# A change to a kernel

A Trainium2 kernel in raw Bass. Each change is traced through the code before it is run; then its result is given, and at the end why.

## The inputs

From the reference program:

~~~python
D_MODEL = 1024
BATCH = 1
SEQ = 256
DEPTH = 2
MEM_LEN = 256
N_EVEN = (DEPTH + 1) // 2
N_ODD = DEPTH // 2
EPS = 1e-6
NEG_BIG = -1e30
TINY = 1e-30
HGRN_HEADS = 4
HGRN_DK = 128
HGRN_DV = 128
HGRN_WIDTH = HGRN_HEADS * HGRN_DK
HGRN_CHUNK = 64
CONV_CH = D_MODEL - HGRN_WIDTH
CONV_WIDTH = 31
EVEN_IN = 4 * HGRN_WIDTH + 2 * CONV_CH
DA_HEADS = 8
DA_HEAD_DIM = 64
DA_VDIM = 2 * DA_HEAD_DIM
ODD_IN = 3 * DA_HEADS * 2 * DA_HEAD_DIM
Q_BLOCK = 128
REL_BUCKETS = 32
REL_MAX_DIST = 128
XA_HEADS = 4
XA_HEAD_DIM = D_MODEL // XA_HEADS
N_GROUPS = 4
EXPERTS_PER_GROUP = 4
N_EXPERTS = N_GROUPS * EXPERTS_PER_GROUP
TOP_K = 2
EXPERT_FF = 512
kernel_name = "hybrid_hgrn2_conv_diffattn_hmoe"
_drawn_inputs = setup_inputs
def setup_inputs(seed: int = 0) -> dict:
    key = jax.random.key(seed)
    ks = iter(jax.random.split(key, 40))
    nrm = lambda shape, scale: jax.random.normal(next(ks), shape, jnp.float32) * scale
    gain = lambda shape: 1.0 + nrm(shape, 0.05)
    D = D_MODEL
    return {
        "x": nrm((BATCH, SEQ, D), 1.0),
        "mem": nrm((BATCH, MEM_LEN, D), 1.0),
        "rel_bias": nrm((REL_BUCKETS, DA_HEADS), 0.5),
        "mem_norm_g": gain((D,)),
        "final_norm_g": gain((D,)),
        "hgrn_lb": nrm((N_EVEN, HGRN_WIDTH), 0.5),
        "norm_mix_g": gain((DEPTH, D)),
        "norm_xattn_g": gain((DEPTH, D)),
        "norm_ffn_g": gain((DEPTH, D)),
        "even_w_in": nrm((N_EVEN, D, EVEN_IN), D ** -0.5),
        "even_w_out": nrm((N_EVEN, HGRN_HEADS * HGRN_DV + CONV_CH, D), (HGRN_HEADS * HGRN_DV + CONV_CH) ** -0.5),
        "hgrn_norm_g": gain((N_EVEN, HGRN_DV)),
        "conv_dw": nrm((N_EVEN, CONV_WIDTH, CONV_CH), CONV_WIDTH ** -0.5),
        "conv_db": nrm((N_EVEN, CONV_CH), 0.02),
        "conv_ln_g": gain((N_EVEN, CONV_CH)),
        "conv_ln_b": nrm((N_EVEN, CONV_CH), 0.02),
        "odd_w_qkv": nrm((N_ODD, D, ODD_IN), D ** -0.5),
        "odd_w_out": nrm((N_ODD, DA_HEADS * DA_VDIM, D), (DA_HEADS * DA_VDIM) ** -0.5),
        "lam_q1": nrm((N_ODD, DA_HEAD_DIM), 0.1),
        "lam_k1": nrm((N_ODD, DA_HEAD_DIM), 0.1),
        "lam_q2": nrm((N_ODD, DA_HEAD_DIM), 0.1),
        "lam_k2": nrm((N_ODD, DA_HEAD_DIM), 0.1),
        "subln_g": gain((N_ODD, DA_VDIM)),
        "xa_wq": nrm((DEPTH, D, D), D ** -0.5),
        "xa_wkv": nrm((DEPTH, D, 2 * D), D ** -0.5),
        "xa_wo": nrm((DEPTH, D, D), D ** -0.5),
        "moe_w_grp": nrm((DEPTH, D, N_GROUPS), D ** -0.5),
        "moe_b_grp": nrm((DEPTH, N_GROUPS), 0.01),
        "moe_w_exp": nrm((DEPTH, D, N_EXPERTS), D ** -0.5),
        "moe_b_exp": nrm((DEPTH, N_EXPERTS), 0.01),
        "moe_w1": nrm((DEPTH, N_EXPERTS, D, EXPERT_FF), D ** -0.5),
        "moe_w3": nrm((DEPTH, N_EXPERTS, D, EXPERT_FF), D ** -0.5),
        "moe_w2": nrm((DEPTH, N_EXPERTS, EXPERT_FF, D), EXPERT_FF ** -0.5),
    }
def setup_inputs(seed=0):
    import zlib
    import numpy as np
    out = dict(_drawn_inputs(seed))
    spreads = {}
    factors = {'moe_b_grp': 3.312, 'moe_b_exp': 8.0}
    for name, (base, spread) in spreads.items():
        noise = np.random.default_rng([zlib.crc32(name.encode()), seed]).standard_normal(out[name].shape)
        drawn = base * np.exp(spread * noise) if base else spread * noise
        out[name] = __import__('jax').numpy.asarray(drawn.astype(out[name].dtype))
    for name, factor in factors.items():
        out[name] = (out[name] * factor).astype(out[name].dtype)
    return out
~~~

## The kernel

This version passes the check below. Parts that the changes do not touch are left out, as marked.

~~~python
import math
from contextlib import ExitStack
import numpy as np
import concourse.bass as bass
# ... lines 5 to 10 stand in the diff
P = 128
D, S, M = 1024, 256, 256
KD = D // P
TB = S // P
DEPTH = 2
EPS = 1e-6
# ... lines 17 to 22 stand in the diff
FF = 512
CONVW = 31
PAD = CONVW - 1
HH = 4
DH = 8
# ... lines 28 to 30 left out
RELS = 32
LEVELS = 7
LN_SPLIT = 2.0 ** 60
N_MIX0, N_MEM, N_XA0, N_FFN0, N_MIX1, N_XA1, N_FFN1, N_FINAL = range(8)
DVE_UNITS = (10, 11, 14, 15)
R_DB, R_LNG, R_LNB, R_HG, R_SUB, R_LB = 0, 4, 8, 12, 13, 14
ROWS = 18
NR = NG + NE
O_GAINS = 5 * P + NE
O_VECS = O_GAINS + 7 * KD
O_RBIAS = O_VECS + ROWS
# ... lines 42 to 45 left out
def t5_onehot():
    rel = 2 * P - 1 - np.arange(BW)
    n = np.maximum(rel, 0)
    half = RELS // 2
# ... lines 50 to 71 left out
class Own:
    def __init__(self, eng):
        self.eng, self.base, self.n, self.last = eng, {}, {}, None
    def value(self, sem):
        return self.base.get(sem.name, 0) + self.n.get(sem.name, 0)
    def inc(self, ins, sem):
        self.n[sem.name] = self.n.get(sem.name, 0) + 1
        ins.then_inc(sem, 1)
        self.last = (sem, self.value(sem))
    def wait(self, back=0):
        self.eng.wait_ge(self.last[0], self.last[1] - back)
# ... lines 83 to 88 left out
            assert self.n[s.name] == k, (s.name, self.n[s.name], k)
            self.base[s.name], self.n[s.name] = self.outer[s.name] + times * k, 0
# ... lines 91 to 98 stand in the diff
        x = sb("x", [P, TB, D])
        xs = sb("xs", [P, TB, D])
        hT = sb("hT", [P, KD, S])
        memT = sb("memT", [P, KD, M])
        kmem = sb("kmem", [P, KD, M])
        vmem = sb("vmem", [P, TB, D])
        AR = 13432
        arena = sb("arena", [P, AR])
# ... lines 107 to 110 left out
        ps = ctx.enter_context(nc.psum_tensor("ps", [P, 8, 512], F32))
# ... lines 112 to 114 left out
        gains = small[:, O_GAINS:O_VECS].rearrange("p (n k) -> p n k", k=KD)
        vecs = small[:, O_VECS:O_RBIAS]
# ... lines 117 to 126 left out
        sub = st[:, 124:125]
# ... lines 128 to 131 left out
        def carve(at, shape):
            n = int(np.prod(shape))
            assert at + n <= AR, (at, n)
            v = arena[:, at:at + n]
            if len(shape) == 2:
                return v.rearrange("p (a b) -> p a b", b=shape[1])
# ... lines 138 to 143 stand in the diff
        qh = carve(3072, [1024])
        kh = carve(4096, [1024])
        vh = carve(5120, [TB, 512])
        gh = carve(6144, [TB, 512])
        upad = carve(7168, [HH, PAD + S])
        cacc = carve(8312, [HH, S])
        Ebuf = [carve(1024, [1024]), carve(0, [1024])]
        Qt = [carve(9336, [1024]), carve(10360, [1024])]
        Kt = [carve(11384, [1024]), carve(12408, [1024])]
        scanmask = xs[:, 0, :]
        lntmp = xs[:, 1, :]
        scoresT = xs[:, 0, :].rearrange("p (a b) -> p a b", b=P)
        crossT = carve(0, [HH, P])
# ... lines 157 to 162 stand in the diff
        onehot = early[0:RELS + 1, 256 + DH:]
        t5stage = carve(11384, [BW])[0:DH, :]
        qd = carve(0, [DH, S])
        kd = carve(2048, [DH, S])
        vd = carve(4096, [TB, D])
        biasd = carve(6144, [DH, 2 * P])
        biasrev = carve(4096, [DH, 2 * P])
        sD = [carve(8192, [2, 2, S]), carve(9216, [2, 2, S])]
# ... lines 171 to 179 stand in the diff
        pturn = [carve(1792, [S]), carve(2048, [S])]
        hturn = carve(2304, [S])
# ... lines 182 to 201 left out
        def bank(b):
            return ps[:, b, :]
        def pair(pj):
            b = 2 * (pj % 2)
# ... lines 206 to 218 stand in the diff
            expert_done y_out
# ... lines 220 to 232 stand in the diff
         expert_done, y_out,
         xp, xg, xh, xH, xsil, xhid, xT, xt, xY, xy, xdone, xstep) = (q[n] for n in names)
# ... lines 235 to 253 left out
        def slot(L, u):
            return (L * LAYER_UNITS + u) % SLOTS
        def arrival(L, u):
            return 16 * ((L * LAYER_UNITS + u) // SLOTS + 1)
# ... lines 258 to 261 left out
        def wait_read(eng, L, u):
            s_, v_ = read_count(L, u)
            eng.wait_ge(s_, v_)
        def wait_source(eng, n, blk):
            if n == N_MIX0:
                eng.wait_ge(x_in, 16)
            elif n == N_MEM:
                eng.wait_ge(mem_in, 16)
            elif n in (N_XA0, N_FFN0, N_XA1, N_FFN1):
                wait_read(eng, 0 if n in (N_XA0, N_FFN0) else 1, 11 if n in (N_XA0, N_XA1) else 15)
            else:
                eng.wait_ge(x_new, (2 if n == N_MIX1 else 4) - 1 + blk)
        def norm_buffers(n):
            if n == N_MEM:
                return kmem[:, :, :].rearrange("p a b -> p (a b)").rearrange("p (b d) -> p b d", b=TB), vmem, memT
            return x, xs, hT
# ... lines 278 to 283 stand in the diff
        def _(sp):
            sp.dma_start(x[:, :, :], a["x"][0].rearrange("(b p) d -> p b d", p=P)).then_inc(x_in, 16)
            sp.wait_ge(small_in, 16)
            for L in range(DEPTH):
                for u in range(PROJ):
                    if u >= SLOTS:
                        sp.wait_ge(proj_done, L * PROJ + u - SLOTS + 1)
# ... lines 291 to 294 left out
                    sp.dma_start(ring[:, s_, :].rearrange("p (k n) -> p k n", k=KD),
                                 proj_source(L, u)).then_inc(landed[s_], 16)
                def load_expert(e, j, r):
                    s_ = slot(L, PROJ + EU * j + r)
                    if r < 2:
                        w = a["moe_w1" if r == 0 else "moe_w3"][L]
                        sp.dma_start(ring[:, s_, :],
                                     w[bass.ds(e, 1), :, :].rearrange("e (p k) f -> p (e k f)", k=KD)
                                     ).then_inc(landed[s_], 16)
                    else:
                        w = a["moe_w2"][L]
                        sp.dma_start(ring[:, s_, :].rearrange("p (c n) -> p c n", c=2),
                                     w[bass.ds(e, 1), :, :].rearrange("e (c r m) d -> r (e c) (m d)", c=2, m=2)
                                     ).then_inc(landed[s_], 16)
                for j in range(2):
                    for r in range(EU):
                        sp.wait_ge(proj_done, L * PROJ + PROJ - SLOTS + EU * j + r + 1)
# ... lines 312 to 317 left out
            for b in range(TB):
                sp.wait_ge(y_out, b + 1)
                sp.dma_start(out[0].rearrange("(b p) d -> p b d", p=P)[:, b, :], xs[:, b, :]).then_inc(out_done, 16)
# ... lines 321 to 327 stand in the diff
            own = Own(act)
            act.dma_start(small[:, :], a["small"]).then_inc(small_in, 16)
            act.dma_start(early, a["early"]).then_inc(early_in, 16)
            act.wait_ge(small_in, 16)
            act.dma_start(norm_buffers(N_MEM)[0], a["mem"][0].rearrange("(b p) d -> p b d", p=P)).then_inc(mem_in, 16)
# ... lines 333 to 335 left out
            own.wait()
            act.dma_start(bias_dram.ap(), t5stage).then_inc(t5_stored, 16)
# ... lines 338 to 342 left out
            def norm(n):
                src, dst, _ = norm_buffers(n)
                wait_source(act, n, 0)
                own.inc(s.activation(dst[:, 0, :], src[:, 0, :], ACT.Square, accum_out=ss[:, 0:1]), sq_act)
                act.wait_ge(ms_ready, n + 1)
                own.inc(s.activation(rt, ms, ACT.Sqrt), rt_ready)
# ... lines 349 to 355 stand in the diff
                    own.inc(s.activation(norm_buffers(n)[2][:, k, :], bank(4 + k // 2)[:, (k % 2) * S:(k % 2 + 1) * S],
                                         ACT.Copy, scale=gains[:, n, k:k + 1]), hT_act)
            def read_unit(L, u, dst, func=ACT.Copy):
                act.wait_ge(proj_done, L * PROJ + u + 1)
                own.inc(s.activation(dst, pair(L * PROJ + u), func), proj_read_act)
            def read_unit_T(L, u, dst, func=ACT.Copy):
                act.wait_ge(proj_done, L * PROJ + u + 1)
                own.inc(s.activation(dst, pair(L * PROJ + u).rearrange("p a (f t) -> p (a f) t", f=2), func),
                        proj_read_act)
            def flat(v):
                return v.rearrange("p (a b) -> p a b", a=2)
            def mixer0():
# ... lines 368 to 386 stand in the diff
                read_unit_T(0, 7, kmem[:, 4:8, :])
                level_exp(6)
                read_unit(0, 8, vmem[:, :, 0:512])
                level_exp(7)
                read_unit(0, 9, vmem[:, :, 512:1024])
                level_exp(8)
                act.wait_ge(o_done, 1)
# ... lines 394 to 412 stand in the diff
                else:
                    read_unit(1, u, vmem[:, :, 512 * (u - 8):512 * (u - 7)])
            def mixer1():
# ... lines 416 to 428 stand in the diff
                    act.wait_ge(dat_done, j + 1)
# ... lines 430 to 433 left out
                for j in range(DH):
# ... lines 435 to 444 left out
                    if j >= 1:
# ... lines 446 to 461 stand in the diff
                    for j in range(2):
                        own.inc(s.activation(px[:, c, j, :], bank(4 + c)[:, j * M:(j + 1) * M], ACT.Exp,
                                             bias=xmx[:, 2 * c + j:2 * c + j + 1], scale=1.0 / 16,
                                             accum_out=xsum[:, 2 * c + j:2 * c + j + 1]), xexp_ready)
                for c in range(4):
                    i, hp = c // 2, c % 2
# ... lines 468 to 477 stand in the diff
                norm_T(N_FFN0 if L == 0 else N_FFN1)
# ... lines 479 to 484 left out
                with act.Fori(0, NE // 2) as it:
                    own.enter(it, per)
                    for j in range(2):
# ... lines 488 to 493 left out
                        with act.If(x1 > x0):
                            with act.Fori(x0, x1) as X:
                                act.wait_ge(xH, X + 1)
                                s.activation(silx, bank(4)[:, 0:S], ACT.Silu).then_inc(xsil, 1)
# ... lines 498 to 503 stand in the diff
            norm_T(N_MEM)
# ... lines 505 to 520 left out
        def _(dve):
            v = nc.vector
            own = Own(dve)
            def step(ins, sem_=None):
                own.inc(ins, dve_step if sem_ is None else sem_)
# ... lines 526 to 545 left out
            def norm(n):
                src, dst, _ = norm_buffers(n)
# ... lines 548 to 550 left out
                dve.wait_ge(sq_act, n + 1)
                own.inc(v.tensor_scalar(ms, ss, 1.0 / D, EPS, ALU.mult, ALU.add), ms_ready)
# ... lines 553 to 559 stand in the diff
                    own.inc(v.tensor_scalar(norm_buffers(n)[2][:, k, :], bank(4 + k // 2)[:, (k % 2) * S:(k % 2 + 1) * S],
                                            gains[:, n, k:k + 1], None, ALU.mult), hT_dve)
                own.wait()
            def add_unit(L, u):
                h = (u % 2) * 512
                dve.wait_ge(proj_done, L * PROJ + u + 1)
# ... lines 566 to 573 left out
            def forget():
# ... lines 575 to 578 left out
                own.wait()
# ... lines 580 to 588 left out
            def mixer0():
# ... lines 590 to 593 left out
                def args(lev):
                    b0, b1, m = halves(bcum, lev)
                    e0, e1, _ = halves(Ebuf[lev % 2], lev)
# ... lines 597 to 603 left out
                def mul(lev):
                    q0_, q1_, _ = halves(Qt[lev % 2], lev)
                    k0_, k1_, _ = halves(Kt[lev % 2], lev)
                    e0, e1, _ = halves(Ebuf[lev % 2], lev)
# ... lines 608 to 613 stand in the diff
                    b_ = 4 + 2 * (lev % 2)
                    src = ps[:, b_:b_ + 2, :].rearrange("p a (n t) -> p (a n) t", t=P)
# ... lines 616 to 619 left out
                    else:
                        t_ = lntmp.rearrange("p (n t) -> p n t", t=P)
# ... lines 622 to 624 left out
                def tap():
# ... lines 626 to 637 left out
                    own.wait()
# ... lines 639 to 641 left out
                dve.wait_ge(upad_zero, 1)
                dve.wait_ge(mixc_in, 16)
# ... lines 644 to 653 stand in the diff
                    tap()
# ... lines 655 to 669 left out
                o_ = oh[:, :, :].rearrange("p b (h c) -> p (b h) c", c=P)
                step(v.tensor_tensor(o_, o_, ors[:, 0:8].unsqueeze(2).to_broadcast([P, 8, P]), ALU.mult))
                step(v.tensor_tensor(oh[:, :, :], oh[:, :, :], gh[:, :, :], ALU.mult), on_ready)
                dve.wait_ge(ct_done, 1)
                for b_ in range(TB):
                    own.inc(v.bn_stats(bn[:, 6 * b_:6 * b_ + 6], bank(4 + b_)), dve_step)
                own.wait()
                for b_ in range(TB):
                    own.inc(v.bn_aggr(mv[:, 2 * b_:2 * b_ + 2], bn[:, 6 * b_:6 * b_ + 6]), dve_step)
                own.wait()
                own.inc(v.tensor_scalar(cve, mv.rearrange("p (b t) -> p b t", t=2)[:, :, 1], EPS, None, ALU.add), cv_ready)
                dve.wait_ge(cr_ready, 1)
                step(v.reciprocal(crs, crt))
# ... lines 683 to 688 stand in the diff
                def front(j):
# ... lines 690 to 698 left out
                def back(j):
# ... lines 700 to 707 left out
                    own.wait()
# ... lines 709 to 720 left out
                own.wait()
                head_norm(od, odsq, DH, 2)
                for b_ in range(TB):
# ... lines 724 to 729 stand in the diff
                for c in range(4):
                    dve.wait_ge(xsc_done, 4 * L + c + 1)
# ... lines 732 to 735 left out
                for c in range(4):
                    dve.wait_ge(xexp_ready, 8 * L + 2 * c + 2)
# ... lines 738 to 743 stand in the diff
                n = N_FFN0 if L == 0 else N_FFN1
# ... lines 745 to 807 left out
                def at(t, b_, e):
# ... lines 809 to 862 left out
            def further(e, n):
                x0, x1 = rounds(v, e)
                with dve.If(x1 > x0):
                    with dve.Fori(x0, x1) as X:
# ... lines 867 to 869 left out
                        r_ = rank[:, :, bass.ds(e, 1)]
# ... lines 871 to 905 left out
            dve.wait_ge(fgain_in, 16)
            dve.wait_ge(xs_act, N_FINAL + 1)
# ... lines 908 to 910 left out
        def _(pe):
# ... lines 912 to 914 left out
            t.matmul(bank(4)[0:DH, 0:BW], table, onehot, start=True, stop=True).then_inc(t5_row, 1)
            def norm_T(n):
                dst = norm_buffers(n)[1]
# ... lines 918 to 925 stand in the diff
                    for b in range(TB):
                        at = (k % 2) * S + b * P
                        ins = t.transpose(bank(4 + k // 2)[:, at:at + P],
                                          dst[:, b, :].rearrange("p (r k) -> p k r", k=KD)[:, k, :], ident)
# ... lines 930 to 937 stand in the diff
                    wait_read(pe, *divmod(pj - 2, PROJ))
                pe.wait_ge(landed[slot(L, u)], arrival(L, u))
                w = ring[:, slot(L, u), :].rearrange("p (k n) -> p k n", k=KD)
                dst = pair(pj)
                if transposed:
                    for f in range(4) if part is None else (2 * part, 2 * part + 1):
                        for k in range(KD):
                            ins = t.matmul(dst[:, f // 2, (f % 2) * S:(f % 2 + 1) * S], w[:, k, f * P:(f + 1) * P],
                                           src[:, k, :], start=(k == 0), stop=(k == KD - 1))
                else:
                    for b in range(TB) if part is None else (part,):
                        for k in range(KD):
                            ins = t.matmul(dst[:, b, :], src[:, k, b * P:(b + 1) * P], w[:, k, :],
                                           start=(k == 0), stop=(k == KD - 1))
                if part != 0:
                    ins.then_inc(proj_done, 1)
            def mixer0():
                def level(lev):
# ... lines 956 to 971 left out
                    for i in range(8):
                        at = i * P
# ... lines 974 to 987 stand in the diff
                unit(0, 7, memT, True)
# ... lines 989 to 1006 left out
                pe.wait_ge(conv_done, HH)
# ... lines 1008 to 1011 left out
                ins.then_inc(ct_done, 1)
                pe.wait_ge(on_ready, 1)
                for h in range(HH):
                    for b in range(TB):
                        at = (h % 2) * S + b * P
                        ins = t.transpose(bank(6 + h // 2)[:, at:at + P], oh[:, b, h * P:(h + 1) * P], ident)
                ins.then_inc(ot_done, 1)
                pe.wait_ge(cn_ready, TB)
                for c in range(HH):
                    for b in range(TB):
                        at = (c % 2) * S + b * P
# ... lines 1023 to 1043 stand in the diff
                        pe.wait_ge(dsc_read, 2 * j)
                    for h in range(2):
# ... lines 1046 to 1054 left out
                for j in range(DH):
# ... lines 1056 to 1062 left out
                    for h in range(2):
                        for c in range(i + 1):
                            at = (h * (i + 1) + c) * P
# ... lines 1066 to 1069 left out
                    if j >= 1:
                        pe.wait_ge(do_read, j)
# ... lines 1072 to 1077 left out
                pe.wait_ge(do_read, DH)
                pe.wait_ge(on_ready, 1 + TB)
                for h in range(DH):
                    for b in range(TB):
                        at = (h % 2) * S + b * P
# ... lines 1083 to 1097 stand in the diff
                    i, hp = c // 2, c % 2
                    for j in range(2):
# ... lines 1100 to 1103 left out
                    ins.then_inc(xsc_done, 1)
                for c in range(4):
                    pe.wait_ge(xp_ready, 4 * L + c + 1)
                    for m in range(2):
                        for j in range(2):
                            at = (2 * m + j) * P
                            ins = t.transpose(bank(4 + c)[:, at:at + P], px[:, c, j, m * P:(m + 1) * P], ident)
                    ins.then_inc(xpt_done, 1)
                pe.wait_ge(xpt_read, 4 * (L + 1))
                for f in range(KD):
                    for m in range(2):
                        ins = t.matmul(bank(4 + f // 2)[:, (f % 2) * S:(f % 2 + 1) * S], vmem[:, m, f * P:(f + 1) * P],
# ... lines 1116 to 1124 stand in the diff
                wait_hT(n)
                for b in range(TB):
# ... lines 1127 to 1144 left out
                def first(j, tokens, done, start_sem=None):
# ... lines 1146 to 1163 left out
                def second(j, hidden, dst, swap, done):
                    pe.wait_ge(landed[slot(L, PROJ + EU * j + 2)], where(j, 2))
                    w = ring[:, slot(L, PROJ + EU * j + 2), :].rearrange("p (c m n) -> p c m n", c=2, m=2)
                    for c in range(2):
                        for m in range(2):
                            at = m * P + c * CAP
                            for o in range(2):
                                half = slice(64 * (o ^ swap), 64 * (o ^ swap) + 64)
# ... lines 1172 to 1193 left out
                with pe.Fori(0, NE // 2) as it:
                    for j in range(2):
# ... lines 1196 to 1213 left out
                        with pe.If(x1 > x0):
                            with pe.Fori(x0, x1) as X:
# ... lines 1216 to 1229 left out
                                for b in range(TB):
                                    for o in range(2):
                                        half = slice(64 * o, 64 * o + 64)
# ... lines 1233 to 1287 left out
~~~

## The check

Each version is built for the chip and then run in the instruction-level simulator with its race detector on. The run must end, and the outputs must be finite and agree with the reference within bounds. A version can fail by a data race, a semaphore race, a deadlock, NaN or inf, wrong values, a read of memory that it has not written, or a refusal by the build. The simulator fills memory that was never written with NaN and refuses most reads of bytes that still belong to an earlier tile.

## Change 1, to the kernel above

~~~diff
--- before.py
+++ after.py
@@ -5,6 +5,7 @@
 from concourse import mybir
 F32 = mybir.dt.float32
 I32 = mybir.dt.int32
+R32 = mybir.dt.float32r
 ALU = mybir.AluOpType
 ACT = mybir.ActivationFunctionType
 AX = mybir.AxisListType
@@ -17,6 +18,7 @@
 UNIT = 4096
 SLOTS = 6
 PROJ = 16
+PIECES = 4
 NE, NG, EPG = 16, 4, 4
 EU = 3
 CAP = 64
@@ -91,8 +93,12 @@
 def build(nc, a, out):
     ctx = ExitStack()
     with ctx:
+        offsets = {}
         def sb(name, shape, dt=F32):
+            offsets[name] = (nc.sbuf_base + 31) // 32 * 32
             return ctx.enter_context(nc.sbuf_tensor(name, shape, dt))
+        def in_place_of(name, at, shape):
+            return nc.alloc_sbuf_tensor_at(f"{name}_{at}_r", [P, *shape], R32, offset=offsets[name] + 4 * at)
         def sem(name):
             return ctx.enter_context(nc.semaphore(name))
         ring = sb("ring", [P, SLOTS, UNIT])
@@ -138,6 +144,10 @@
             if len(shape) == 3:
                 return v.rearrange("p (a b c) -> p a b c", b=shape[1], c=shape[2])
             return v
+        hThi = in_place_of("hT", 0, [KD, S])
+        hTlo = {True: in_place_of("arena", 9336, [KD, S]), False: in_place_of("xs", 0, [KD, S])}
+        pieces = {True: (in_place_of("kmem", 0, [PIECES, 512]), in_place_of("vmem", 0, [PIECES, 512])),
+                  False: (in_place_of("arena", 1024, [PIECES, 512]), in_place_of("arena", 3072, [PIECES, 512]))}
         fgate = carve(0, [1024])
         logf = carve(1024, [1024])
         bcum = carve(2048, [1024])
@@ -157,6 +167,7 @@
         oh = carve(9336, [TB, 512])
         ohsq = carve(11384, [TB, 512])
         cnorm = carve(10360, [TB, 512])
+        csilu = carve(11384, [HH, S])
         early = carve(12408, [EARLY])
         lamrow = early[:, 0:256].rearrange("p (i n) -> p i n", i=4)
         table = early[0:RELS + 1, 256:256 + DH]
@@ -171,9 +182,9 @@
         aTD = carve(10240, [2, TB, P])
         odsq = carve(10752, [TB, D])
         od = xs
-        qx = carve(0, [KD, S])
-        px = carve(2048, [4, 2, M])
-        pxT = carve(4096, [TB, 4, S])
+        qx = carve(5120, [KD, S])
+        px = carve(7168, [4, 2, M])
+        pxT = carve(9216, [TB, 4, S])
         hsel = carve(0, [KD, P])
         psel = carve(1024, [TB, P])
         pgate = [carve(1280, [TB, P]), carve(1536, [TB, P])]
@@ -206,13 +217,13 @@
             return ps[:, b:b + 2, :]
         landed = [sem(f"landed{i}") for i in range(SLOTS)]
         names = """x_in mem_in small_in mixc_in early_in t5_stored t5_in
-            fgain_in out_done proj_done proj_read_act proj_read_dve act_step dve_step upad_zero
+            fgain_in out_done piece_hi piece_lo piece_used hi_ready lo_ready qk_zero proj_done proj_read_act proj_read_dve act_step dve_step upad_zero
             t5_row t5_read t5_turned t5_ready lb_zero lb_exp lam_dot lam_exp
-            sq_act ms_ready rt_ready rs_ready xs_act xs_dve tr_done hT_act hT_dve x_new
+            sq_act ms_ready rt_ready rs_ready xs_act xs_dve tr_done cs_ready hT_act hT_dve x_new
             f_ready ln_ready k_ready conv_done arg_ready exp_ready lev_ready
             lev_done lev_read cross_done cross_read o_done o_read o_sq oms_ready ort_ready on_ready
-            ot_done ot_read ct_done cv_ready cr_ready cn_ready cb_done cb_read
-            xsc_done xmax_ready xexp_ready xp_ready xpt_done xpt_read xo_done xo_read
+            ot_done ct_done cv_ready cr_ready cn_ready cb_done
+            xsc_done xmax_ready xexp_ready xp_ready xpt_done xpt_read xo_done
             dsc_done dsc_read dmax_ready dexp_ready da_ready dat_done dat_read do_done do_read
             rl_done rexp_in rexp_ready member_ready rank_done table_ready
             psel_ready g_done hsel_ready h_done sil_ready hid_ready t_done hturn_ready pturn_ready scatter_done y_done ysb_ready
@@ -220,13 +231,13 @@
             xp xg xh xH xsil xhid xT xt xY xy xdone xstep""".split()
         q = {n: sem(n) for n in names}
         (x_in, mem_in, small_in, mixc_in, early_in, t5_stored, t5_in,
-         fgain_in, out_done, proj_done, proj_read_act, proj_read_dve, act_step, dve_step, upad_zero,
+         fgain_in, out_done, piece_hi, piece_lo, piece_used, hi_ready, lo_ready, qk_zero, proj_done, proj_read_act, proj_read_dve, act_step, dve_step, upad_zero,
          t5_row, t5_read, t5_turned, t5_ready, lb_zero, lb_exp, lam_dot, lam_exp,
-         sq_act, ms_ready, rt_ready, rs_ready, xs_act, xs_dve, tr_done, hT_act, hT_dve, x_new,
+         sq_act, ms_ready, rt_ready, rs_ready, xs_act, xs_dve, tr_done, cs_ready, hT_act, hT_dve, x_new,
          f_ready, ln_ready, k_ready, conv_done, arg_ready, exp_ready, lev_ready,
          lev_done, lev_read, cross_done, cross_read, o_done, o_read, o_sq, oms_ready, ort_ready, on_ready,
-         ot_done, ot_read, ct_done, cv_ready, cr_ready, cn_ready, cb_done, cb_read,
-         xsc_done, xmax_ready, xexp_ready, xp_ready, xpt_done, xpt_read, xo_done, xo_read,
+         ot_done, ct_done, cv_ready, cr_ready, cn_ready, cb_done,
+         xsc_done, xmax_ready, xexp_ready, xp_ready, xpt_done, xpt_read, xo_done,
          dsc_done, dsc_read, dmax_ready, dexp_ready, da_ready, dat_done, dat_read, do_done, do_read,
          rl_done, rexp_in, rexp_ready, member_ready, rank_done, table_ready,
          psel_ready, g_done, hsel_ready, h_done, sil_ready, hid_ready, t_done, hturn_ready, pturn_ready, scatter_done, y_done, ysb_ready,
@@ -278,6 +289,30 @@
         def rounds(e_, e):
             return (e_.value_load(xtab[0:1, bass.ds(e, 1)], min_val=0, max_val=64),
                     e_.value_load(xtab[0:1, bass.ds(e + 1, 1)], min_val=0, max_val=64))
+        SPLIT = [u for u in range(PROJ) if not 6 <= u < 10]
+        T_MIX, T_OUT, T_XA, T_XO = range(4)
+        def split_at(L, u):
+            return L * len(SPLIT) + SPLIT.index(u)
+        def piece(L, u, k):
+            hi, lo = pieces[u < 6]
+            return split_at(L, u) * KD + k, hi[:, k % PIECES, :], lo[:, k % PIECES, :]
+        def wait_piece_used(eng, L, u, k):
+            n, k = split_at(L, u), k - PIECES
+            if k < 0:
+                n, k = n - 1, k + KD
+            if n < 0:
+                return
+            if k == KD - 1:
+                L_, i_ = divmod(n, len(SPLIT))
+                eng.wait_ge(proj_done, L_ * PROJ + SPLIT[i_] + 1)
+            else:
+                eng.wait_ge(piece_used, n * (KD - 1) + k + 1)
+        def turn_lo(L, t_):
+            return hTlo[L == 0 and t_ == T_MIX]
+        def norm_turn(n):
+            return {N_MIX0: (0, T_MIX), N_XA0: (0, T_XA), N_MIX1: (1, T_MIX), N_XA1: (1, T_XA)}.get(n)
+        def plain_turns(n):
+            return sum(norm_turn(m) is None for m in range(n + 1))
         TAPS_BEFORE, TAPS_PER_LEVEL = 8, 3
         block = ctx.enter_context(nc.Block())
         @block.sync
@@ -321,7 +356,20 @@
             sp.wait_ge(out_done, 32)
         @block.gpsimd
         def _(pool):
-            nc.gpsimd.memset(upad[:, :, 0:PAD], 0.0).then_inc(upad_zero, 1)
+            g_ = nc.gpsimd
+            g_.memset(upad[:, :, 0:PAD], 0.0).then_inc(upad_zero, 1)
+            for L in range(DEPTH):
+                for u in SPLIT:
+                    for k in range(KD):
+                        n, hi, lo = piece(L, u, k)
+                        pool.wait_ge(piece_hi, n + 1)
+                        g_.tensor_tensor(lo, ring[:, slot(L, u), k * 512:(k + 1) * 512], hi.bitcast(F32),
+                                         ALU.subtract).then_inc(piece_lo, 1)
+                    if (L, u) == (0, 5):
+                        pool.wait_ge(t5_stored, 16)
+                        pool.wait_ge(proj_done, 6)
+                        for b_ in (*Qt, *Kt):
+                            g_.memset(b_, 0.0).then_inc(qk_zero, 1)
         @block.scalar
         def _(act):
             s = nc.scalar
@@ -349,7 +397,23 @@
                 act.wait_ge(rs_ready, n + 1)
                 ins = s.activation(dst[:, 0, :], src[:, 0, :], ACT.Copy, scale=rs[:, 0:1])
                 own.inc(ins, xs_act)
+            def split(L, u, half):
+                for k in range(4 * half, 4 * half + 4):
+                    n, hi, _ = piece(L, u, k)
+                    if k == 0:
+                        act.wait_ge(landed[slot(L, u)], arrival(L, u))
+                    wait_piece_used(act, L, u, k)
+                    own.inc(s.activation(hi, ring[:, slot(L, u), k * 512:(k + 1) * 512], ACT.Copy), piece_hi)
+            def turn_hi(src, b, scale=1.0):
+                own.inc(s.activation(hThi[:, 2 * b:2 * b + 2, :], src, ACT.Copy, scale=scale), hi_ready)
             def norm_T(n):
+                if norm_turn(n) is not None:
+                    for k in range(KD):
+                        if k % 2 == 0:
+                            act.wait_ge(tr_done, 4 * n + k // 2 + 1)
+                        own.inc(s.activation(hThi[:, k, :], bank(4 + k // 2)[:, (k % 2) * S:(k % 2 + 1) * S],
+                                             ACT.Copy, scale=gains[:, n, k:k + 1]), hi_ready if k % 2 else act_step)
+                    return
                 for k in range(4):
                     if k % 2 == 0:
                         act.wait_ge(tr_done, 4 * n + k // 2 + 1)
@@ -368,19 +432,31 @@
                 def level_exp(lev):
                     act.wait_ge(arg_ready, lev)
                     own.inc(s.activation(Ebuf[lev % 2], Ebuf[lev % 2], ACT.Exp), exp_ready)
+                split(0, 0, 0)
+                split(0, 0, 1)
+                split(0, 1, 0)
                 read_unit(0, 0, flat(cacc[:, :, :].rearrange("p a b -> p (a b)")), ACT.Sigmoid)
+                split(0, 1, 1)
+                split(0, 2, 0)
                 read_unit_T(0, 1, upad[:, :, PAD:])
                 constants()
+                split(0, 2, 1)
+                split(0, 3, 0)
                 read_unit(0, 2, flat(fgate), ACT.Sigmoid)
+                split(0, 3, 1)
+                split(0, 4, 0)
+                read_unit(0, 3, flat(qh), ACT.Silu)
                 act.wait_ge(f_ready, 1)
                 own.inc(s.activation(lntmp, lntmp, ACT.Ln), act_step)
                 own.inc(s.activation(logf, logf, ACT.Ln), ln_ready)
-                read_unit(0, 3, flat(qh), ACT.Silu)
+                split(0, 4, 1)
+                split(0, 5, 0)
+                read_unit(0, 4, vh[:, :, :])
+                split(0, 5, 1)
                 level_exp(1)
                 level_exp(2)
-                read_unit(0, 4, vh[:, :, :])
+                read_unit(0, 5, gh[:, :, :], ACT.Sigmoid)
                 level_exp(3)
-                read_unit(0, 5, gh[:, :, :], ACT.Sigmoid)
                 level_exp(4)
                 read_unit_T(0, 6, kmem[:, 0:4, :])
                 level_exp(5)
@@ -394,19 +470,29 @@
                 own.inc(s.activation(oh[:, :, :], ps[:, 4:6, :], ACT.Copy), o_read)
                 own.wait()
                 own.inc(s.activation(ohsq[:, :, :], oh[:, :, :], ACT.Square), o_sq)
+                split(0, 10, 0)
                 act.wait_ge(oms_ready, 1)
                 own.inc(s.activation(ort[:, 0:8], oms[:, 0:8], ACT.Sqrt), ort_ready)
                 act.wait_ge(ot_done, 1)
-                own.inc(s.activation(hT[:, 0:4, :], ps[:, 6:8, :].rearrange("p a (f t) -> p (a f) t", f=2),
-                                     ACT.Copy, scale=vecs[:, R_HG:R_HG + 1]), ot_read)
+                for b in range(2):
+                    turn_hi(bank(6 + b).rearrange("p (f t) -> p f t", f=2), b, vecs[:, R_HG:R_HG + 1])
                 act.wait_ge(cv_ready, 1)
                 own.inc(s.activation(crt, cve, ACT.Sqrt), cr_ready)
                 for c in range(HH):
                     if c % 2 == 0:
                         act.wait_ge(cb_done, c // 2 + 1)
-                    own.inc(s.activation(hT[:, 4 + c, :], bank(4 + c // 2)[:, (c % 2) * S:(c % 2 + 1) * S], ACT.Silu,
+                    own.inc(s.activation(csilu[:, c, :], bank(4 + c // 2)[:, (c % 2) * S:(c % 2 + 1) * S], ACT.Silu,
                                          bias=vecs[:, R_LNB + c:R_LNB + c + 1],
-                                         scale=vecs[:, R_LNG + c:R_LNG + c + 1]), cb_read)
+                                         scale=vecs[:, R_LNG + c:R_LNG + c + 1]), cs_ready)
+                for b in range(2):
+                    act.wait_ge(cs_ready, 2 * b + 2)
+                    turn_hi(csilu[:, 2 * b:2 * b + 2, :], 2 + b)
+                out_units(0)
+            def out_units(L):
+                split(L, 10, 1)
+                split(L, 11, 0)
+                split(L, 11, 1)
+                split(L, 12, 0)
             def read_memory(u):
                 if u < 8:
                     read_unit_T(1, u, kmem[:, 4 * (u - 6):4 * (u - 5), :])
@@ -416,13 +502,18 @@
                 act.wait_ge(t5_stored, 16)
                 act.dma_start(biasrev, bass.AP(bias_dram, 0, [[1, P], [BW, DH], [1, 2 * P]])).then_inc(t5_in, 16)
                 for u in range(4):
+                    split(1, u, 1)
+                    split(1, u + 1, 0)
                     act.wait_ge(proj_done, PROJ + u + 1)
                     dst = (qd if u < 2 else kd)[:, 4 * (u % 2):4 * (u % 2) + 4, :]
                     own.inc(s.activation(dst, pair(PROJ + u).rearrange("p a (f t) -> p (a f) t", f=2), ACT.Copy,
                                          scale=0.125 if u < 2 else 1.0), proj_read_act)
                 act.wait_ge(t5_turned, 1)
                 own.inc(s.activation(biasd, ps[:, 4:8, :].rearrange("p a (h k) -> p (a h) k", h=2), ACT.Copy), t5_ready)
+                split(1, 4, 1)
+                split(1, 5, 0)
                 read_unit(1, 4, vd[:, :, 0:512])
+                split(1, 5, 1)
                 read_unit(1, 5, vd[:, :, 512:1024])
                 def back(j):
                     hp, i = j // 2, j % 2
@@ -446,16 +537,20 @@
                         back(j - 1)
                 read_memory(9)
                 back(DH - 1)
-                own.wait()
+                split(1, 10, 0)
+                act.wait_ge(do_read, DH)
                 own.inc(s.activation(odsq, od[:, :, :], ACT.Square), o_sq)
                 act.wait_ge(oms_ready, 2)
                 own.inc(s.activation(ort, oms, ACT.Sqrt), ort_ready)
                 for b in range(4):
                     act.wait_ge(ot_done, 2 + b)
-                    own.inc(s.activation(hT[:, 2 * b:2 * b + 2, :], bank(4 + b).rearrange("p (f t) -> p f t", f=2),
-                                         ACT.Copy, scale=sub), ot_read)
+                    turn_hi(bank(4 + b).rearrange("p (f t) -> p f t", f=2), b, sub)
+                out_units(1)
             def cross_attention(L):
+                split(L, 12, 1)
+                split(L, 13, 0)
                 read_unit_T(L, 12, qx[:, 0:4, :])
+                split(L, 13, 1)
                 read_unit_T(L, 13, qx[:, 4:8, :])
                 for c in range(4):
                     act.wait_ge(xmax_ready, 4 * L + c + 1)
@@ -468,10 +563,13 @@
                     act.wait_ge(xpt_done, 4 * L + c + 1)
                     own.inc(s.activation(pxT[:, :, 2 * hp:2 * hp + 2, i * P:(i + 1) * P],
                                          bank(4 + c).rearrange("p (m h t) -> p m h t", m=2, h=2), ACT.Copy), xpt_read)
+                split(L, 14, 0)
                 for b in range(4):
                     act.wait_ge(xo_done, 4 * L + b + 1)
-                    own.inc(s.activation(hT[:, 2 * b:2 * b + 2, :], bank(4 + b).rearrange("p (f t) -> p f t", f=2),
-                                         ACT.Copy), xo_read)
+                    turn_hi(bank(4 + b).rearrange("p (f t) -> p f t", f=2), b)
+                split(L, 14, 1)
+                split(L, 15, 0)
+                split(L, 15, 1)
             def moe(L):
                 if L == DEPTH - 1:
                     act.dma_start(fgain, a["final_norm_g"].unsqueeze(0).broadcast_to([P, D])).then_inc(fgain_in, 16)
@@ -498,6 +596,8 @@
                                 act.wait_ge(xY, X + 1)
                                 s.activation(ysbx, bank(4), ACT.Copy).then_inc(xy, 1)
                     own.leave(NE // 2, per)
+                if L + 1 < DEPTH:
+                    split(L + 1, 0, 0)
             norm(N_MIX0)
             norm_T(N_MIX0)
             norm(N_MEM)
@@ -553,7 +653,23 @@
                 dve.wait_ge(rt_ready, n + 1)
                 step(v.reciprocal(rs, rt), rs_ready)
                 step(v.tensor_scalar(dst[:, 1, :], src[:, 1, :], rs[:, 1:2], None, ALU.mult), xs_dve)
+            def turn_lo_part(L, t_, b, src, gain=None, waits=True):
+                if waits:
+                    dve.wait_ge(hi_ready, 4 * (4 * L + t_) + b + 1)
+                for k in range(2):
+                    lo, hi = turn_lo(L, t_)[:, 2 * b + k, :], hThi[:, 2 * b + k, :].bitcast(F32)
+                    done = lo_ready if k else dve_step
+                    if gain is None:
+                        own.inc(v.tensor_tensor(lo, src[:, k * S:(k + 1) * S], hi, ALU.subtract), done)
+                    else:
+                        own.inc(v.scalar_tensor_tensor(out=lo, in0=src[:, k * S:(k + 1) * S], scalar=gain(k), in1=hi,
+                                                       op0=ALU.mult, op1=ALU.subtract), done)
             def norm_T(n):
+                if norm_turn(n) is not None:
+                    dve.wait_ge(tr_done, 4 * n + 4)
+                    for b in range(4):
+                        turn_lo_part(*norm_turn(n), b, bank(4 + b), lambda k: gains[:, n, 2 * b + k:2 * b + k + 1])
+                    return
                 for k in range(4, 8):
                     if k % 2 == 0:
                         dve.wait_ge(tr_done, 4 * n + k // 2 + 1)
@@ -608,6 +724,7 @@
                     dve.wait_ge(exp_ready, lev)
                     if lev == 1:
                         wait_read(dve, 0, 3)
+                        dve.wait_ge(qk_zero, 4)
                     own.inc(v.tensor_tensor(q1_, halves(qh, lev)[1], e1, ALU.mult), dve_step)
                     step(v.tensor_tensor(k0_, halves(kh, lev)[0], e0, ALU.mult), lev_ready)
                 def take(lev):
@@ -644,10 +761,6 @@
                 for _ in range(TAPS_BEFORE):
                     tap()
                 forget()
-                dve.wait_ge(t5_stored, 16)
-                for b_ in (*Qt, *Kt):
-                    own.inc(v.memset(b_, 0.0), dve_step)
-                own.wait()
                 args(1)
                 args(2)
                 for _ in range(TAPS_BEFORE):
@@ -683,6 +796,10 @@
                 for b_ in range(TB):
                     own.inc(v.tensor_scalar(cnorm[:, b_, :], bank(4 + b_), mv[:, 2 * b_:2 * b_ + 1], crs[:, b_:b_ + 1],
                                             ALU.subtract, ALU.mult), cn_ready)
+                for b_ in range(2):
+                    turn_lo_part(0, T_OUT, b_, bank(6 + b_), lambda k: vecs[:, R_HG:R_HG + 1])
+                for b_ in range(2):
+                    turn_lo_part(0, T_OUT, 2 + b_, csilu[:, 2 * b_:2 * b_ + 2, :].rearrange("p a b -> p (a b)"))
                 add_unit(0, 10)
                 add_unit(0, 11)
             def mixer1():
@@ -724,6 +841,9 @@
                     o_ = od[:, b_, :].rearrange("p (h c) -> p h c", c=P)
                     own.inc(v.tensor_tensor(o_, o_, ors[:, 8 * b_:8 * b_ + 8].unsqueeze(2).to_broadcast([P, 8, P]),
                                             ALU.mult), on_ready)
+                dve.wait_ge(ot_done, 5)
+                for b_ in range(4):
+                    turn_lo_part(1, T_OUT, b_, bank(4 + b_), lambda k: sub)
                 add_unit(1, 10)
                 add_unit(1, 11)
             def cross_attention(L):
@@ -738,6 +858,8 @@
                     step(v.reciprocal(xrc[:, 2 * c:2 * c + 2], xsum[:, 2 * c:2 * c + 2]))
                     own.inc(v.tensor_tensor(px[:, c, :, :], px[:, c, :, :],
                                             xrc[:, 2 * c:2 * c + 2].unsqueeze(2).to_broadcast([P, 2, M]), ALU.mult), xp_ready)
+                for b_ in range(4):
+                    turn_lo_part(L, T_XO, b_, bank(4 + b_))
                 add_unit(L, 14)
                 add_unit(L, 15)
             def moe(L):
@@ -918,8 +1040,7 @@
                 if n == N_MIX0:
                     pe.wait_ge(t5_read, 1)
                 if n == N_MEM:
-                    pe.wait_ge(hT_act, 4 * n)
-                    pe.wait_ge(hT_dve, 4 * n)
+                    pe.wait_ge(lo_ready, 4)
                 pe.wait_ge(xs_act, n + 1)
                 pe.wait_ge(xs_dve, n + 1)
                 for k in range(KD):
@@ -930,8 +1051,28 @@
                     if k % 2 == 1:
                         ins.then_inc(tr_done, 1)
             def wait_hT(n):
-                pe.wait_ge(hT_act, 4 * (n + 1))
-                pe.wait_ge(hT_dve, 4 * (n + 1))
+                pe.wait_ge(hT_act, 4 * plain_turns(n))
+                pe.wait_ge(hT_dve, 4 * plain_turns(n))
+            def split_unit(L, u, t_, transposed, first=False):
+                pj = L * PROJ + u
+                if pj >= 2:
+                    wait_read(pe, *divmod(pj - 2, PROJ))
+                dst = pair(pj)
+                h_lo = turn_lo(L, t_)
+                for k in range(KD):
+                    n, w_hi, w_lo = piece(L, u, k)
+                    if first and k % 2 == 0:
+                        pe.wait_ge(lo_ready, 4 * (4 * L + t_) + k // 2 + 1)
+                    pe.wait_ge(piece_lo, n + 1)
+                    for i, (w, h) in enumerate(((w_hi, hThi), (w_hi, h_lo), (w_lo, hThi))):
+                        for f in range(4 if transposed else 2):
+                            if transposed:
+                                o_, l_, r_ = dst[:, f // 2, (f % 2) * S:(f % 2 + 1) * S], w[:, f * P:(f + 1) * P], h[:, k, :]
+                            else:
+                                o_, l_, r_ = dst[:, f, :], h[:, k, f * P:(f + 1) * P], w
+                            ins = t.matmul(o_, l_, r_, start=(k == 0 and i == 0 and not (transposed and f % 2)),
+                                           stop=(k == KD - 1 and i == 2), skip_group_check=True)
+                    ins.then_inc(piece_used if k < KD - 1 else proj_done, 1)
             def unit(L, u, src, transposed, part=None):
                 pj = L * PROJ + u
                 if pj >= 2:
@@ -974,14 +1115,13 @@
                         ins = t.matmul(bank(4 + 2 * (lev % 2) + i // 4)[:, (i % 4) * P:(i % 4 + 1) * P],
                                        kk[:, at:at + P], qq[:, at:at + P], start=True, stop=True)
                     ins.then_inc(lev_done, 1)
-                wait_hT(N_MIX0)
                 for u in range(4):
-                    unit(0, u, hT, True)
+                    split_unit(0, u, T_MIX, True, u == 0)
                 wait_hT(N_MEM)
+                split_unit(0, 4, T_MIX, False)
                 level(0)
-                unit(0, 4, hT, False)
+                split_unit(0, 5, T_MIX, False)
                 level(1)
-                unit(0, 5, hT, False)
                 level(2)
                 unit(0, 6, memT, True)
                 level(3)
@@ -1023,21 +1163,18 @@
                         ins = t.transpose(bank(4 + c // 2)[:, at:at + P], cnorm[:, b, c * P:(c + 1) * P], ident)
                     if c % 2 == 1:
                         ins.then_inc(cb_done, 1)
-                pe.wait_ge(ot_read, 1)
-                pe.wait_ge(cb_read, HH)
-                unit(0, 10, hT, False)
-                unit(0, 11, hT, False)
+                split_unit(0, 10, T_OUT, False, True)
+                split_unit(0, 11, T_OUT, False)
             def mixer1():
-                wait_hT(N_MIX1)
                 for u in range(4):
-                    unit(1, u, hT, True)
+                    split_unit(1, u, T_MIX, True, u == 0)
                 pe.wait_ge(t5_in, 16)
                 for h in range(DH):
                     ins = t.matmul(bank(4 + h // 2)[:, (h % 2) * S:(h % 2 + 1) * S], anti, biasrev[:, h, :],
                                    start=True, stop=True)
                 ins.then_inc(t5_turned, 1)
-                unit(1, 4, hT, False)
-                unit(1, 5, hT, False)
+                split_unit(1, 4, T_MIX, False)
+                split_unit(1, 5, T_MIX, False)
                 def scores(j):
                     hp, i = j // 2, j % 2
                     if j >= 1:
@@ -1083,15 +1220,13 @@
                         ins = t.transpose(bank(4 + h // 2)[:, at:at + P], od[:, b, h * P:(h + 1) * P], ident)
                     if h % 2 == 1:
                         ins.then_inc(ot_done, 1)
-                pe.wait_ge(ot_read, 5)
-                unit(1, 10, hT, False)
-                unit(1, 11, hT, False)
+                split_unit(1, 10, T_OUT, False, True)
+                split_unit(1, 11, T_OUT, False)
             def cross_attention(L):
                 n = N_XA0 if L == 0 else N_XA1
                 norm_T(n)
-                wait_hT(n)
-                unit(L, 12, hT, True)
-                unit(L, 13, hT, True)
+                split_unit(L, 12, T_XA, True, True)
+                split_unit(L, 13, T_XA, True)
                 wait_read(pe, L, 9)
                 wait_read(pe, L, 13)
                 for c in range(4):
@@ -1116,9 +1251,8 @@
                                        pxT[:, m, f // 2, :], start=(m == 0), stop=(m == 1))
                     if f % 2 == 1:
                         ins.then_inc(xo_done, 1)
-                pe.wait_ge(xo_read, 4 * (L + 1))
-                unit(L, 14, hT, False)
-                unit(L, 15, hT, False)
+                split_unit(L, 14, T_XO, False, True)
+                split_unit(L, 15, T_XO, False)
             def moe(L):
                 n = N_FFN0 if L == 0 else N_FFN1
                 norm_T(n)
~~~

### Trace

1. The diff, in order.
- `R32`, `PIECES = 4`, `offsets`, `in_place_of`: float32r views laid over existing SBUF tensors.
- Views: `hThi` over hT. `hTlo` over arena 9336 or xs. `pieces[True]` over kmem (hi) and vmem (lo). `pieces[False]` over arena 1024 and 3072.
- `csilu` at 11384; qx, px, pxT move to 5120, 7168, 9216.
- Semaphores: piece_hi, piece_lo, piece_used, hi_ready, lo_ready, qk_zero, cs_ready come in; ot_read, cb_read, xo_read go out.
- Helpers: `SPLIT` (12 units a layer), `piece`, `wait_piece_used`, `turn_lo`, `plain_turns`.
- Pool: makes the lo pieces and zeroes Qt and Kt.
- ACT: `split`, `turn_hi`, reordered mixer0, splits in every phase.
- DVE: `turn_lo_part`, qk_zero wait, memsets of Qt and Kt removed.
- PE: `split_unit` with three products a piece, and changed waits.

2. `split_unit` start flags. Does an odd f without `start` add to stale PSUM? For a transposed unit at k=0, i=0, f=0 starts bank 0 of the pair and clears that bank's bits. Then f=1 writes columns 256..511 without a start; their bits are clear, so it overwrites, as the Trainium skill's PSUM page states for trn2. f=2 and f=3 repeat this in the next bank. Later k and i add. At k=7, i=2 the last matmul raises proj_done. Untransposed, each f has its own bank and start. The flags hold.

3. Piece counts. Unit (0,0) has n=0..7 on slots 0,1,2,3,0,1,2,3. At k=4 ACT waits `piece_used` ≥ 0*7+0+1 = 1. Unit (0,1), k=0 waits for (0,0) k=4: ≥ 5. Its k=3 waits for k=7, which is proj_done 1. For (1,0), k=0, split_at is 12 and the predecessor is (0,15), k=4: 11*7+4+1 = 82. PE raises seven piece_used per unit, so 77+5 = 82 agrees. PE waited `piece_lo` before each use, so Pool has also read the old hi by then.

4. Does ACT block itself in mixer0? `split(0,5,0)` reaches k=3 and needs proj_done 5, unit 4. Unit 4 needs `split(0,4,1)`, issued earlier, and the reading of unit 2, also earlier. `split(0,5,1)` comes after the read of unit 4 and needs PE inside unit 5, which needs unit 3 read; that precedes it. Pool's memset needs proj_done 6, and DVE asks for `qk_zero` only at level 1; on PE, unit 5 precedes level(1). The printed waits make no cycle.

5. Turn halves. `norm_T` on ACT raises hi_ready at odd k, four per turn. `turn_lo_part` waits for 4*(4L+t)+b+1: the first is 1, T_OUT of layer 0 begins at 5, and layer 1 T_XO ends at 32. With xs as lo, DVE first waits tr_done 4n+4, so the transposes out of xs are finished. In mixer1 it waits ot_done 5 = 1+4 before overwriting od. `csilu` is read by ACT after cs_ready, and by DVE after hi_ready. These hold.

6. Pool's memset of Qt and Kt. hTlo for MIX0 lies on Qt (9336..11384), last read by unit 5; `proj_done, 6` covers that. t5stage is covered by t5_stored. lamrow, in Kt[1], is read in lines left out; pieces of units after `constants()` sit behind it on ACT, and the rest is not printed.

7. Arena pieces. `split(0,10,0)` overwrites logf and bcum, and Pool overwrites qh and kh, behind `o_done, 1`. `split(1,10,0)` follows `back(DH - 1)`; Pool's lo covers 3072..5120, where vd's first block starts at 4096. Whether ACT's `back` waits do_done is left out, though the replaced `own.wait()` suggests ACT itself writes od. In cross attention, qx now starts at 5120, clear of the pieces. No failure shows.

8. kmem and vmem pieces at their very first use. `norm_buffers(N_MEM)` returns kmem as source and vmem as destination: the normalised memory lies in vmem, and PE transposes it. Pieces of (0,0) use those same bytes. For k=0..3, `wait_piece_used` has n−1 = −1 and returns at once. What holds ACT and Pool back?

9. The hi side. ACT writes kmem after its `norm_T(N_MEM)`, which waits tr_done. PE's transposes waited `xs_act` and `xs_dve`, so both engines' scalings have read kmem. The kmem side closes.

10. The lo side. N_MEM is n=1. ACT's plain turn loop is `for k in range(4)` with `act.wait_ge(tr_done, 4 * n + k // 2 + 1)` at k=0 and 2: values 5 and 6. Value 6 means transposes k=0..3 are done. k=4..7 bring tr_done to 7 and 8, and only DVE waits for those. ACT then runs `split(0, 0, 0)`: landed, hi piece 0, piece_hi 1. Pool waits only `piece_hi, n + 1` and writes lo piece 0, vmem words 0..511.

11. Does PE still read those words? Its transposes take `dst[:, b, :].rearrange("p (r k) -> p k r", k=KD)[:, k, :]`, words 8r+k of each block. For k=4, b=0 those are 4, 12, 20 ... 1020; the first 64 are inside 0..511. The four pieces cover all 2048 words, both blocks.

12. Could another wait order Pool behind tr_done 8? The first `piece_used` wait that would imply PE has passed its transposes is for k=4, after the four exposed pieces. `wait_hT(N_MEM)` holds PE, not Pool. `lo_ready, 4` concerns MIX0 and precedes the transposes. Pool's earlier instruction is the upad memset. `landed[0]` is an SP load. The Trainium skill's overview says the engines are independent and synchronise only by semaphores. ACT's lines between `norm_T(N_MEM)` and mixer0 are left out, but no printed line orders this write. In time Pool would usually be late, four ACT copies plus a hi piece behind; that is not an order.

13. Legality. Pool's operands are all in SBUF, none in PSUM. The DVE `scalar_tensor_tensor` has one PSUM tensor input, one SBUF tensor and a pointer scalar. Float32r operands of the matmuls are written by instructions with a float32r output. No refusal shows.

14. Weighing: the counts, flags and later reuses hold. The unordered pair is Pool's first four lo pieces in vmem against PE's N_MEM transposes k=4..7, met near the start on every schedule. The forecast is a data race; what stays uncertain is an unprinted wait on ACT.

Verdict before the run: it fails with a data race (chance of passing: 27 in 100).

### Result

The version failed with a data race.

~~~text
RaceCondition: Single-core race (core 0)
WRITE(vmem_0_r_53) without proper synchronization with prior op READ(vmem) which is PE instruction #26, but this WRITE is only synchronized with PE instructions through #25.
Prior Instruction I-3086 :  PE Matmult out=[dt.float32@ps_set+3072:[[4096, 128], [1, 128]]] in=[dt.float32@small_set:[[1090, 128], [1, 128]], dt.float32@vmem_set+4:[[2048, 128], [8, 128]]] start_tensor_calc=True stop_tensor_calc=True is_transpose=True tile_size=(128, 128) tile_position=(0, 0) 
Current Instruction I-214 :  PL TensorTensor wait:S[piece_hi]>=1 out=[dt.float32r@vmem_0_r_53_set:[[2048, 128], [1, 512]]] in=[dt.float32@ring_set:[[24576, 128], [1, 512]], dt.float32@kmem_0_r_52_set:[[2048, 128], [1, 512]]] op=AluOpType.subtract  update:S[piece_lo]++1
~~~

## Trying a fix

Steps 10 to 12 found this: PE #26 is the N_MEM transpose k=4, b=0, reading `vmem` from word 4; I-214 is Pool's first `lo` piece, ordered only behind k=3 (#25). Pool itself needs `tr_done` at 8; later `vmem` pieces already follow PE's reads.

~~~diff
--- before.py
+++ after.py
@@ -359,4 +359,5 @@
             g_ = nc.gpsimd
             g_.memset(upad[:, :, 0:PAD], 0.0).then_inc(upad_zero, 1)
+            pool.wait_ge(tr_done, 4 * (N_MEM + 1))
             for L in range(DEPTH):
                 for u in SPLIT:
~~~

`tr_done` reaches 8 with the last N_MEM transpose, so every `lo` write follows all reads of the normalised memory. Those transposes need `lo_ready` at 4 from DVE and nothing from Pool's pieces, so no cycle arises; later increments come from PE in order. The risk is a second fault hidden by the first, in left-out lines such as the reads of `lamrow` or ACT's `back`, or in the float32r values. Chance of passing: 77 in 100.

The patched version passed the check.

The run confirms that the wait removes the reported race and that no second fault stops the check; the patched version was not run on a chip. The patch cures the fault: Pool's `lo` writes now follow every N_MEM transpose. ACT's `hi` pieces may still overlap transposes k = 4 to 7; the overlap of the `lo` pieces with them was the fault itself. The `lo` pieces k = 1 to 3 were exposed like the first; only from k = 4 on did the `piece_used` wait order them behind PE's reads. The wait need not stand on Pool itself: an ACT wait for the same count before `split(0, 0, 0)` would order Pool too, through `piece_hi`.

## Why change 1 failed

The rule comes from the code and the skill's overview page: engines run in parallel, and only semaphores order them. Before the change the first printed write over the normalised memory in `vmem` was `read_unit(0, 8, ...)`, behind the `proj_done` of a unit that PE runs after its transposes. A chip is exposed too: an early Pool write would corrupt memT. Which side wins in time was not run.

The trace in hindsight. The forecast was right, and steps 10 and 11 decided it. Step 12 guesses at timing: "four ACT copies plus a hi piece behind". After the wait for 6 the printed order guarantees only the copies for k=2 and k=3 and the hi piece, so the count of four holds only from the wait for 5.

Steps 6, 7 and 12 leaned on left-out lines. The message settles step 12: no unprinted ACT wait ordered the write. The patched version's pass clears the doubts of steps 6 and 7 in the simulator only.

To carry over. When a change lays new buffers over a tensor that another engine still reads, check for each writer, on the first trips that skip the reuse wait, that its semaphore chain covers the last read, not just the half that one engine on that chain consumes.
